# A change to a kernel

A Trainium2 kernel in raw Bass. Each change is traced through the code before it is run; then its result is given, and at the end why.

## The inputs

From the reference program:

~~~python
D_MODEL = 1024
BATCH = 1
SEQ = 256
DEPTH = 2
CHUNK = 64
N_A_LAYERS = DEPTH // 2
N_B_LAYERS = DEPTH - N_A_LAYERS
SSM_EXPAND = 2
D_INNER = SSM_EXPAND * D_MODEL
SSM_HEAD_DIM = 64
SSM_HEADS = D_INNER // SSM_HEAD_DIM
SSM_GROUPS = 8
SSM_HEADS_PER_GROUP = SSM_HEADS // SSM_GROUPS
D_STATE = 128
D_CONV = 4
CONV_DIM = D_INNER + 2 * SSM_GROUPS * D_STATE
D_IN_PROJ = 2 * D_INNER + 2 * SSM_GROUPS * D_STATE + SSM_HEADS
DT_MIN = 1e-3
DT_MAX = 1e-1
SB_HEADS = 16
SB_HEAD_DIM = D_MODEL // SB_HEADS
SB_WIDTH = SB_HEADS * SB_HEAD_DIM
Q_BLOCK = 128
D_FF = 4 * D_MODEL
DEEPNORM_ALPHA = (2 * DEPTH) ** 0.25
DEEPNORM_BETA = (8 * DEPTH) ** -0.25
LN_EPS = 1e-5
RMS_EPS = 1e-5
DEPTH_2 = 1
H_A = 8
HD_A = 64
W_A = H_A * HD_A
MOBA_BLOCK = 256
MOBA_TOPK = 3
Q_CHUNK = 64
NUM_BUCKETS = 32
MAX_EXACT = NUM_BUCKETS // 2
MAX_DISTANCE = 128
H_B = 4
HD_B = 128
W_B = H_B * HD_B
CONV_K = 4
DN_CHUNK = 64
N_GROUPS = 4
EXPERTS_PER_GROUP = 8
TOPK_IN_GROUP = 2
D_FF_EXPERT = 256
def setup_inputs(seed=0):
    out = dict(first_inputs(seed))
    for name, value in second_inputs(seed + 1).items():
        if name != "x":
            out[name + "_2"] = value
    return out
def setup_inputs(seed=0):
    import zlib
    import numpy as np
    out = dict(_drawn_inputs(seed))
    spreads = {}
    factors = {'ssm_conv_b': 3.473,
     'rel_bias_2': 3.225,
     'final_norm_w_2': 7.716,
     'norm1_w_2': 8.0,
     'norm2_w_2': 5.204,
     'b_mod_2': 3.135,
     'onorm_w_2': 8.0,
     'b_rg_2': 8.0,
     'b_re_2': 45.626}
    for name, (base, spread) in spreads.items():
        noise = np.random.default_rng([zlib.crc32(name.encode()), seed]).standard_normal(out[name].shape)
        drawn = base * np.exp(spread * noise) if base else spread * noise
        out[name] = jnp.asarray(drawn.astype(out[name].dtype))
    for name, factor in factors.items():
        out[name] = (out[name] * factor).astype(out[name].dtype)
    return out
~~~

## The kernel

This version passes the check below. Parts that the changes do not touch are left out, as marked.

~~~python
from contextlib import ExitStack
import concourse.bass as bass
from concourse import mybir
F32 = mybir.dt.float32
F32R = mybir.dt.float32r
ACT = mybir.ActivationFunctionType
ALU = mybir.AluOpType
AX_X = mybir.AxisListType.X
P = 128
T = 256
TT = T // P
D = 1024
KD = D // P
ALPHA = 4.0 ** 0.25
# ... lines 15 to 23 left out
SB_PAIRS = 8
EXPERTS = 32
# ... lines 26 to 29 left out
AHEAD = 4
COUNTS = [("in", 24), ("out", 8), ("mod0", 4), ("mlp0", 32), ("mod1", 4), ("k", 4), ("q", 4), ("v", 4), ("o", 4),
          ("mod2", 4), ("mlp1", 32), ("mod3", 4), ("qa", 2), ("ka", 2), ("va", 2), ("conv2", 6), ("zb", 2), ("gate", 8),
          ("mod4", 4), ("up_a", 2), ("up_b", 2), ("wout2", 4), ("mod5", 4), ("moe", 96)]
# ... lines 34 to 58 left out
ROWS_W = _n
SMALL_W = 76
TABLE_W = 384
CROWD = P
MOE_ORDER = [0, 1]
for _e in range(1, 33):
    _g, _n = divmod(_e, 8)
# ... lines 66 to 78 stand in the diff
    return PLACE[name, n]
def gate_up_at(e, half):
    g, n = divmod(e, 8)
    return at("moe", 24 * g + (half if n == 0 else 3 * n - 1 + half))
def down_at(e):
    g, n = divmod(e, 8)
    return at("moe", 24 * g + (3 * n + 4 if n < 7 else 23))
CONV_HALVES = (1, 1, 2, 1, 1, 2, 1, 1)
CONV_IN_HEAD = {1: 1, 2: 2, 4: 3, 5: 4, 7: 5}
def up_at(m, e):
# ... lines 89 to 94 stand in the diff
    eng.wait_ge(sem, value)
class Steps:
    def __init__(self, eng, sem):
        self.eng, self.sem, self.n = eng, sem, 0
    def __call__(self, instruction):
        self.n += 1
        instruction.then_inc(self.sem, 1)
        self.eng.wait_ge(self.sem, self.n)
def build(nc, x, weights, small, consts, levels, onehot, cols, rows, ln_rows, rms_rows, b_mod, rel_bias, out):
    with ExitStack() as ctx:
        def mem(name, kib, shape, dt=F32):
            return nc.alloc_sbuf_tensor_at(name, shape, dt, offset=16512 + int(kib * 1024))
# ... lines 107 to 109 left out
        PS = ctx.enter_context(nc.psum_tensor("banks", [P, 8, 512], F32))
# ... lines 111 to 129 left out
        before = const[:, slice(*CONST["before"])]
# ... lines 131 to 159 left out
        ysq = mem("y_sq", 102, [P, 2, T])
        ysk = [mem(f"y_skip{b}", 200 + b, [P, T]) for b in range(2)]
        rbuf = [mem(f"relu{b}", 160 + 2 * b, [P, 512]) for b in range(2)]
        sbuf = [mem(f"relu_sq{b}", 164 + 2 * b, [P, 512]) for b in range(2)]
        aTh = [mem(f"act_hi{b}", 168 + 2 * b, [P, 2, T], F32R) for b in range(2)]
        aTl = [mem(f"act_lo{b}", 172 + 2 * b, [P, 2, T], F32R) for b in range(2)]
        pre = mem("pre_norm", 176, [P, TT, D])
# ... lines 167 to 177 stand in the diff
        hn0 = mem("normed0", 160, [P, TT, D])
        hn = mem("normed", 128, [P, TT, D])
        qaT = mem("qaT", 160, [P, 4, T])
        kaT = mem("kaT", 164, [P, 4, T])
        va = mem("va", 168, [P, TT, 512])
        zb = mem("z_b", 172, [P, TT, 512])
# ... lines 184 to 245 left out
        S = Signals()
        raw_ready = [S[f"raw_ready{j}"] for j in range(RING)]
        def bank(n, m=1):
# ... lines 249 to 253 left out
        def _(sp):
            sp.dma_start(h[:, :, :], x.rearrange("(t p) d -> p t d", p=P)).then_inc(S["x_in"], 16)
            sp.dma_start(const[:, :], consts).then_inc(S["x_in"], 16)
            for u, (name, n) in enumerate(ORDER):
                if u >= RING:
                    sp.wait_ge(S["unit_done"], u - RING + 1)
# ... lines 260 to 270 left out
        def _(act):
            A = act.activation
            step = Steps(act, S["act_step"])
            def split(u):
                if u >= UNITS:
                    return
                act.wait_ge(raw_ready[u % RING], 16 * (u // RING) + 16)
                A(hi[u % RING][:, :], raw[u % RING][:, :], ACT.Copy).then_inc(S["w_hi_done"], 1)
# ... lines 279 to 288 left out
            def softplus(n, ready, before=0):
                act.wait_ge(S[ready[0]], ready[1])
                step(A(st[:, 0:n], sx[:, 0:n], ACT.Abs))
                A(st[:, 0:n], st[:, 0:n], ACT.Exp, scale=-1.0).then_inc(S[ready[2]], 1)
# ... lines 293 to 298 left out
            A(small_hi[:, :], small_raw[:, :], ACT.Copy).then_inc(S["small_hi_done"], 1)
            A(pick[:, :], const[0:32, 0:32], ACT.Copy).then_inc(S["small_hi_done"], 1)
            A(cc["c"], cc["c"], ACT.Silu)
            for n in range(16):
                act.wait_ge(S["unit_done"], at("in", n) + 1)
# ... lines 304 to 311 left out
            def z_read(n):
                act.wait_ge(S["unit_done"], at("in", 16 + n) + 1)
# ... lines 314 to 320 left out
            A(csT_hi[:, :], PS[0:32, 6, 0:T], ACT.Copy).then_inc(S["csT_done"], 1)
            z_read(1)
            def y_square(g):
                act.wait_ge(S["yg_done"], 2 * g + 2)
                wait(act, S["ms_done"], g)
                A(ysq[:, :, :], zT[:, 2 * g:2 * g + 2, :], ACT.Square).then_inc(S["sq_done"], 1)
            def y_high(g):
                for c in range(2):
                    act.wait_ge(S["yn_done"], 2 * g + c + 1)
                    A(yTh[:, c, g, :], zT[:, 2 * g + c, :], ACT.Copy).then_inc(S["yhi"], 1)
            def decay(hp):
                g = hp // 2
                if hp % 2 == 0:
                    act.wait_ge(S["cb_mm"], g + 1)
                    wait(act, S["m_ready"], 2 * g - 2)
                    A(cbs[g % 2][:, :], PS[:, 0, 0:384], ACT.Copy).then_inc(S["cb_read"], 1)
# ... lines 337 to 351 left out
            def plain_splits(name, count, first=0):
                for n in range(first, first + count):
                    split(at(name, n) + AHEAD)
            def relu(m, e):
                if e < 2:
                    act.wait_ge(*(S["rows_done"], m + 1) if e == 0 else (S["unit_done"], up_at(m, 1) + 1))
                else:
                    act.wait_ge(S["unit_done"], up_at(m, e) + 1)
                A(rbuf[e % 2][:, :], PS[:, e if e < 2 else (e + 2) % 4, :], ACT.Relu).then_inc(S["relu_done"], 1)
            def rows_high(m, t):
                act.wait_ge(S["rows_tr"], 2 * m + t + 1)
                for e in range(2):
                    last = A(aTh[e][:, :, t * P:(t + 1) * P], tr_bank(0, 2 + t)[:, 2 * e:2 * e + 2, :], ACT.Copy)
                last.then_inc(S["act_hi"], 1)
            def mlp(m):
                name = f"mlp{m}"
                def high(e):
                    act.wait_ge(S["sq2_done"], CHUNKS * m + e + 1)
                    act.wait_ge(S["unit_done"], mlp_down_at(m, e - 2) + 1)
                    A(aTh[e % 2][:, :, :], sbuf[e % 2][:, :].rearrange("p (c t) -> p c t", c=2), ACT.Copy
# ... lines 372 to 386 left out
            def mod_read(i, bank):
                for c in range(4):
                    act.wait_ge(S["mod_sum"], 4 * i + c + 1)
                    A(mod[:, 2 * i + c // 2, 512 * (c % 2):512 * (c % 2) + 512], PS[:, bank + c, :], ACT.Copy
                      ).then_inc(S["mod_read"], 1)
            plain_splits("out", 7)
            tile_high(1, 0, 0)
            relu(0, 0)
            tile_high(1, 1, 0)
            rows_high(0, 0)
            plain_splits("out", 1, 7)
            mlp(0)
            tile_high(2, 0, 4)
# ... lines 400 to 426 stand in the diff
                if p >= 1:
                    act.wait_ge(S["att_normed"], p)
# ... lines 429 to 445 stand in the diff
            act.wait_ge(S["h_half"], 12 + 2)
            square(0, 0)
            tile_high(4, 0, 4)
            mod_read(2, 0)
            act.wait_ge(S["h_half"], 16 + 2)
            square(0, 1)
            tile_high(4, 1, 4)
            plain_splits("mlp1", 1, 31)
            plain_splits("va", 1)
            act.wait_ge(S["unit_done"], at("va", 1) + 1)
            for t in range(TT):
                A(va[:, t, :], PS[:, 4 + t, :], ACT.Copy).then_inc(S["v_read"], 1)
            split(at("va", 1) + AHEAD)
            plain_splits("zb", 1)
            act.wait_ge(S["unit_done"], at("zb", 1) + 1)
            for t in range(TT):
                A(zb[:, t, :], PS[:, 6 + t, :], ACT.Silu).then_inc(S["z_done"], 1)
            split(at("zb", 1) + AHEAD)
# ... lines 464 to 467 left out
            for n in range(4):
                u = at(("qa", "ka")[n // 2], n % 2)
                act.wait_ge(S["unit_done"], u + 1)
                A((qaT, kaT)[n // 2][:, 2 * (n % 2):2 * (n % 2) + 2, :],
                  PS[:, n, :].rearrange("p (c t) -> p c t", c=2), ACT.Copy, scale=(0.125, 1.0)[n // 2]
                  ).then_inc(S["qk_read"], 1)
                split(u + AHEAD)
            def conv2_first(n):
                act.wait_ge(S["unit_done"], at("conv2", n) + 1)
                for c in range(2):
                    w = cc["conv2_w"][:, 4 * (2 * n + c) + 3:4 * (2 * n + c) + 4]
                    A(acc2[n % 2][:, c, :], PS[:, 6 + n % 2, c * T:(c + 1) * T], ACT.Copy, scale=w
                      ).then_inc(S["conv_first"], 1)
                split(at("conv2", n) + AHEAD)
# ... lines 482 to 488 left out
            def gate_sigmoid(c):
                act.wait_ge(S["unit_done"], at("gate", 2 * c + 1) + 1)
# ... lines 491 to 493 left out
            def probT(n):
                act.wait_ge(S["att_second"], SB_PAIRS + n + 1)
                wait(act, S["att_values"], SB_PAIRS + n - 1)
                A(pTb[n % 2][:, :], PS[:, 2 + n % 2, 0:384], ACT.Copy).then_inc(S["att_read"], 1)
            def ya_high(p):
                act.wait_ge(S["att_values"], SB_PAIRS + 2 * p + 2)
                A(yaTh[:, p, :], PS[:, 4 + p % 2, 0:T], ACT.Copy).then_inc(S["att_oT_hi"], 1)
            conv2_first(0)
            pending = 0
            for n in range(H_A):
                act.wait_ge(S["att_top"], SB_PAIRS + n + 1)
                wait(act, S["att_second"], SB_PAIRS + n - 1)
# ... lines 506 to 522 left out
            A(ecum, ncum, ACT.Exp, scale=-1.0).then_inc(S["small_act"], 1)
# ... lines 524 to 528 left out
            for t in range(TT):
                act.wait_ge(S["n_tr"], t + 1)
                A(NT[:, 4 * t:4 * t + 4, :], tr_bank(0, 2 + t), ACT.Copy).then_inc(S["n_read"], 1)
            gate_sigmoid(1)
            for m in range(1, 7):
                for t in range(TT):
# ... lines 535 to 537 left out
                    A(Ub[:, 4 * t:4 * t + 4, :], tr_bank(0, t), ACT.Copy).then_inc(S["u_read"], 1)
                split(at("gate", m - 1) + AHEAD)
            for n, dst, b in ((1, vn0, 2), (2, S1, 3), (3, R, 2)):
                act.wait_ge(S["vn_mm"], n)
                A(dst[:, :, :], tr_bank(0, b), ACT.Copy).then_inc(S["vn_sb"], 1)
            act.wait_ge(S["o_mm"], 1)
            A(ob[:, 0, :], PS[:, 4, :], ACT.Copy).then_inc(S["o_part"], 1)
            gate_sigmoid(2)
            act.wait_ge(S["o_mm"], 2)
            A(ob[:, 1, :], PS[:, 5, :], ACT.Copy).then_inc(S["o_part"], 1)
# ... lines 548 to 550 left out
            for t in range(TT):
                act.wait_ge(S["yb_tr"], t + 1)
                A(ybTh[:, :, t * P:(t + 1) * P], tr_bank(0, 4 + t), ACT.Copy).then_inc(S["yb_hi"], 1)
# ... lines 554 to 572 left out
            def moe(nt):
# ... lines 574 to 577 left out
                def silu(e):
                    act.wait_ge(S["unit_done"], gate_up_at(e, 1) + 1)
# ... lines 580 to 582 left out
                def group_high(g, half):
                    act.wait_ge(S["tr_done"], 28 + 2 * g + half + 1)
                    A(hgh[g % 2][:, 4 * half:4 * half + 4, :], tr_bank(0, 7), ACT.Copy).then_inc(S["tr_hi"], 1)
# ... lines 586 to 614 left out
        def _(pe):
# ... lines 616 to 629 left out
            def unit_T(u, xT, outs):
                half_T(u, 0, xT, outs[0])
                half_T(u, 1, xT, outs[1]).then_inc(S["unit_done"], 1)
            def tile_N(u, t, xT, k0, ks, outs, start, stop):
                w = split_unit(u, ks)
                for c in range(4 // ks):
                    for k in range(ks):
                        last = product(outs[c][t], [f(k0 + k)[:, t * P:(t + 1) * P] for f in xT],
                                       [s[:, k, 512 * c:512 * c + 512] for s in w],
                                       start and k == 0, stop and k == ks - 1)
                return last
            def unit_N(u, xT, k0, ks, outs, start, stop, nt=TT):
                for t in range(nt):
                    last = tile_N(u, t, xT, k0, ks, outs, start, stop)
                last.then_inc(S["unit_done"], 1)
            def last_two(part):
                part(0, 0)
                part(1, 0).then_inc(S["tile_done"], 1)
                part(0, 1).then_inc(S["unit_done"], 1)
                part(1, 1).then_inc(S["unit_done"], 1)
# ... lines 650 to 666 left out
            def tiles(*parts):
                return [lambda k, s=s: s[:, k, :] for s in parts]
            hT = tiles(hTh, hTl)
# ... lines 670 to 678 left out
            def z_half(n, c):
# ... lines 680 to 682 left out
                if c == 1:
                    last.then_inc(S["unit_done"], 1)
            for n in range(16):
                wait(pe, S["conv_done"], n - 3)
# ... lines 687 to 702 left out
            for n in range(8):
                wait(pe, S["x_read"], n - 3)
# ... lines 705 to 709 left out
            def scores(g):
                wait(pe, S["cb_read"], g)
# ... lines 712 to 714 left out
            def running(hp):
                wait(pe, S["d_read"], hp - 1)
# ... lines 717 to 721 left out
            def head_y(hp):
                pe.wait_ge(S["m_ready"], hp + 1)
                wait(pe, S["y_read"], hp - 1)
# ... lines 725 to 729 left out
            def group_sums(g):
                pe.wait_ge(S["sq_done"], g + 1)
                wait(pe, S["yn_done"], 2 * g)
# ... lines 733 to 763 left out
            def out_unit(n):
                for t in range(TT):
                    last = out_tile(n, t)
                last.then_inc(S["unit_done"], 1)
# ... lines 768 to 783 left out
            def mlp(m, r, between):
# ... lines 785 to 797 left out
                def up(e):
                    pe.wait_ge(*(S["act_lo"], CHUNKS * m + e - 3) if e in (4, 5) else
                               (S["relu_done"], CHUNKS * m + (2 if e == 3 else e - 3)))
                    unit_T(up_at(m, e), hT, [PS[:, (e + 2) % 4, c * T:(c + 1) * T] for c in range(2)])
                def down_tile(e, t):
                    pe.wait_ge(S["act_lo"], CHUNKS * m + max(e + 1, 2))
                    return tile_N(mlp_down_at(m, e), t, tiles(aTh[e % 2], aTl[e % 2]), 0, 2, outs, e == 0,
                                  e == CHUNKS - 1)
                def down(e):
                    for t in range(TT):
                        last = down_tile(e, t)
                    last.then_inc(S["unit_done"], 1)
# ... lines 810 to 815 left out
                up_tile(0, 1).then_inc(S["unit_done"], 1)
                last = up_tile(1, 1)
                last.then_inc(S["unit_done"], 1)
                pe.wait_ge(S["relu_done"], CHUNKS * m + 1)
                half_T(up_at(m, 2), 0, hT, PS[:, 0, 0:T])
                rows_to_T(1)
                half_T(up_at(m, 2), 1, hT, PS[:, 0, T:2 * T]).then_inc(S["unit_done"], 1)
                wait(pe, S["mod_read"], 8 * m)
# ... lines 824 to 827 left out
                last_two(lambda n, t: down_tile(CHUNKS - 2 + n, t))
            mlp(0, 1, lambda: None)
            def v_tile(n, t):
                pe.wait_ge(S["tr_lo"], 8 + 2 * t + n % 2 + 1)
                return tile_N(at("v", n), t, hT, 4 * (n % 2), 4, [[PS[:, 4 + 2 * (n // 2) + c, :] for c in range(TT)]],
                              n % 2 == 0, n % 2 == 1)
            to_T_tile(2, 0, h, 4, 4)
            v_tile(0, 0)
            v_tile(1, 0)
            pe.wait_ge(S["relu_done"], CHUNKS)
            pe.wait_ge(S["mod_part"], 8)
            mod_sum(0, 0)
            to_T_tile(2, 1, h, 4, 4)
# ... lines 841 to 854 stand in the diff
                    last = mm(o[:, T:T + P], k[:, P:T], r[:, P:T], start=True, stop=True)
                last.then_inc(S["att_scores"], 1)
            def sb_sums(p):
# ... lines 858 to 894 stand in the diff
                mod_sum(1, 4)
            mlp(1, 3, second_sum)
            pe.wait_ge(S["relu_done"], 2 * CHUNKS)
            pe.wait_ge(S["mod_part"], 24)
            mod_sum(2, 0)
            def va_zb_tile(n, t):
                pe.wait_ge(S["tr_lo"], 16 + 2 * t + n % 2 + 1)
                return tile_N(at(("va", "zb")[n // 2], n % 2), t, hT, 4 * (n % 2), 4,
# ... lines 903 to 907 left out
            for n in range(3):
                va_zb_tile(n, 1).then_inc(S["unit_done"], 1)
            va_zb_tile(3, 0)
            va_zb_tile(3, 1).then_inc(S["unit_done"], 1)
            pe.wait_ge(S["v_read"], 4 + 2)
# ... lines 913 to 918 left out
            for n in range(4):
                unit_T(at(("qa", "ka")[n // 2], n % 2), hT, [PS[:, n, c * T:(c + 1) * T] for c in range(2)])
            def conv2_half(i):
# ... lines 922 to 924 left out
                last = half_T(at("conv2", n), c, hT, PS[:, 6 + n % 2, c * T:(c + 1) * T])
                if c == 1:
                    last.then_inc(S["unit_done"], 1)
            def gate_tile(n, t):
# ... lines 929 to 931 left out
                last = tile_N(at("gate", n), t, hT, 4 * (n % 2), 4, [[PS[:, 6 + b, :] for b in range(TT)]], n % 2 == 0,
                              n % 2 == 1)
                if t == 1:
                    last.then_inc(S["unit_done"], 1)
            def s_scores(n):
                p, r = n // 2, slice(64 * (n % 2), 64 * (n % 2) + 64)
                wait(pe, S["att_weight"], SB_PAIRS + 2 * n - 2)
# ... lines 939 to 943 left out
            def s_probT(n):
                pe.wait_ge(S["att_normed"], SB_PAIRS + n + 1)
                wait(pe, S["att_read"], SB_PAIRS + n - 1)
                for c in range(3):
                    last = pe.transpose(tr_bank(0, 2 + n % 2)[:, c, :], prob[n % 2][:, c * P:(c + 1) * P], ident)
                last.then_inc(S["att_second"], 1)
            def s_values(n):
                p = n // 2
                pe.wait_ge(S["att_read"], SB_PAIRS + n + 1)
                wait(pe, S["att_oT_lo"], SB_PAIRS + p - 1)
                o, f = PS[64 * (n % 2):64 * (n % 2) + 64, 4 + p % 2, 0:T], slice(64 * n, 64 * n + 64)
                mm(o, va[:, 0, f], pTb[n % 2][:, 0:T], start=True, stop=False)
                mm(o[:, P:T], va[:, 1, f], pTb[n % 2][:, T:384], start=False, stop=True).then_inc(S["att_values"], 1)
# ... lines 957 to 982 left out
            pe.wait_ge(S["att_oT_lo"], SB_PAIRS + 4)
# ... lines 984 to 1076 left out
                unit_N(at("up_a", n), tiles(yaTh, yaTl), 0, 4, [[PS[:, 2 * n + t, :] for t in range(TT)]], True, True)
            pe.wait_ge(S["yb_lo"], 2)
            pe.wait_ge(S["gate_read"], 8)
            last_two(lambda n, t: tile_N(at("up_b", n), t, tiles(ybTh, ybTl), 0, 4,
                                         [[PS[:, 4 + 2 * n + b, :] for b in range(TT)]], True, True))
            def wout2_tile(n, t):
                pe.wait_ge(S["tr_lo"], 20 + 2 * t + n % 2 + 1)
                return tile_N(at("wout2", n), t, hT, 4 * (n % 2), 4, [[PS[:, 2 * (n // 2) + c, :] for c in range(TT)]],
                              n % 2 == 0, n % 2 == 1)
# ... lines 1086 to 1091 left out
            for n in range(4):
                wout2_tile(n, 1).then_inc(S["unit_done"], 1)
# ... lines 1094 to 1104 left out
            def moe(nt):
# ... lines 1106 to 1131 left out
                def scatter_half(g, t):
                    pe.wait_ge(S["yg_sb"], g + 1)
                    wait(pe, S["sc_read"], 2 * g + t)
# ... lines 1135 to 1157 left out
                for e in range(EXPERTS + 1):
                    g, n = divmod(e, 8)
                    if e < EXPERTS:
                        if nt == 1 and n == 0:
                            pe.wait_ge(S["tr_lo"], 28 + 2 * g + 2)
                        wait(pe, S["gu_done"], e - 1 if nt == 1 else 2 * e)
# ... lines 1164 to 1172 left out
                    if e >= 1:
                        before_g, last_n = divmod(e - 1, 8)
                        if nt == 1 and last_n == 0:
                            wait(pe, S["yg_sb"], before_g)
# ... lines 1177 to 1187 left out
        def _(dve):
            tt, ts, stt = dve.tensor_tensor, dve.tensor_scalar, dve.scalar_tensor_tensor
            step = Steps(dve, S["dve_step"])
            def split(u):
                if u >= UNITS:
                    return
                dve.wait_ge(S["w_hi_done"], u + 1)
                tt(lo[u % RING][:, :], raw[u % RING][:, :], hi[u % RING][:, :].bitcast(F32), ALU.subtract
                   ).then_inc(S["w_lo_done"], 1)
            def tr_low(r, n, bank):
                dve.wait_ge(S["tr_hi"], 4 * r + n + 1)
                a = (slice(None), slice(4 * (n % 2), 4 * (n % 2) + 4), slice(n // 2 * P, (n // 2 + 1) * P))
                tt(hTl[a], tr_bank(n, bank), hTh[a].bitcast(F32), ALU.subtract).then_inc(S["tr_lo"], 1)
# ... lines 1201 to 1246 left out
            tt(csT_lo[:, :], PS[0:32, 6, 0:T], csT_hi[:, :].bitcast(F32), ALU.subtract).then_inc(S["small_read"], 1)
# ... lines 1248 to 1256 left out
            def decay_arg(hp):
                dve.wait_ge(S["csb_done"], hp + 1)
                wait(dve, S["y_done"], hp - 2)
# ... lines 1260 to 1265 left out
            def skip(hp):
                dve.wait_ge(S["y_done"], hp + 1)
                wait(dve, S["yg_done"], hp - 1)
                stt(ysk[hp % 2][:, :], xbcT[:, hp, :], cc["skip"][:, hp:hp + 1], PS[:, 4 + hp % 2, 0:T], ALU.mult,
                    ALU.add).then_inc(S["y_read"], 1)
            def mean_square(g):
                dve.wait_ge(S["ms_done"], g + 1)
                ts(yrs[:, 2 * g:2 * g + 2], PS[:, 6, 0:2], 1.0 / 256, RMS_EPS, ALU.mult, ALU.add
                   ).then_inc(S["ms_read"], 1)
            def y_norm(g):
                dve.wait_ge(S["ms_wide"], g + 1)
                for c in range(2):
                    ct = 2 * g + c
                    stt(zT[:, ct, :], zT[:, ct, :], cc["norm_w"][:, ct:ct + 1], PS[:, 6, T:2 * T], ALU.mult,
                        ALU.mult).then_inc(S["yn_done"], 1)
            def y_low(g):
                for c in range(2):
                    dve.wait_ge(S["yhi"], 2 * g + c + 1)
                    tt(yTl[:, 2 * g + c, :], zT[:, 2 * g + c, :], yTh[:, c, g, :].bitcast(F32), ALU.subtract
# ... lines 1285 to 1308 left out
            def plain_splits(name, count, first=0):
                for n in range(first, first + count):
                    split(at(name, n) + AHEAD)
            def halves():
                return [(c, slice(512 * c, 512 * c + 512)) for c in range(2)]
            def ln_sum(r, t, last_unit, banks):
                dve.wait_ge(*(S["tile_done"], r + 1) if t == 0 else (S["unit_done"], last_unit))
# ... lines 1316 to 1322 stand in the diff
                    last = dve.bn_stats(stats[:, t, c, :], pre[:, t, s])
                step(last)
                step(dve.bn_aggr(mv[:, t, :], stats[:, t, :, :].rearrange("p c s -> p (c s)")))
                ts(veps[:, t:t + 1], mv[:, t, 1:2], LN_EPS, None, ALU.add).then_inc(S["ln_var"], 1)
            def ln_gain(r, t):
                dve.wait_ge(S["row_in"], 16 * r + 16)
                step(stt(pre[:, t, :], pre[:, t, :], mv[:, t, 0:1], ln_row[:, 0, :], ALU.subtract, ALU.mult))
            def ln_bias(r, t):
                dve.wait_ge(S["ln_rstd"], TT * r + t + 1 if r < 3 else 6 + 2 * t + 1)
                for c, s in halves():
                    stt(h[:, t, s], pre[:, t, s], rstd[:, t:t + 1], ln_row[:, 1, s], ALU.mult, ALU.add
                        ).then_inc(S["h_half"], 1)
            def layer_norm(r, last_unit, banks):
                ln_sum(r, 0, last_unit, banks)
# ... lines 1337 to 1339 left out
                ln_sum(r, 1, last_unit, banks)
                tile_low(r + 1, 0, banks)
# ... lines 1342 to 1346 left out
                tile_low(r + 1, 1, banks)
# ... lines 1348 to 1354 left out
            def rows_low(m, t):
                dve.wait_ge(S["act_hi"], CHUNKS * m + t + 1)
                for e in range(2):
                    c = slice(t * P, (t + 1) * P)
                    last = tt(aTl[e][:, :, c], tr_bank(0, 2 + t)[:, 2 * e:2 * e + 2, :], aTh[e][:, :, c].bitcast(F32),
                              ALU.subtract)
                last.then_inc(S["act_lo"], 1)
            def mlp(m, mods):
                name = f"mlp{m}"
                def low(e):
                    dve.wait_ge(S["act_hi"], CHUNKS * m + e + 1)
                    tt(aTl[e % 2][:, :, :], sbuf[e % 2][:, :].rearrange("p (c t) -> p c t", c=2),
                       aTh[e % 2][:, :, :].bitcast(F32), ALU.subtract).then_inc(S["act_lo"], 1)
# ... lines 1368 to 1375 left out
                for e in range(3, CHUNKS):
# ... lines 1377 to 1380 left out
                    for n in (mods[e - 3:e - 2] if e < 8 else mods[5:7] if e == 8 else mods[e - 2:e - 1]):
                        mod_part(n)
# ... lines 1383 to 1385 left out
            def mod_part(n):
# ... lines 1387 to 1389 left out
                for s in range(4):
                    c = 4 * (u % 2) + s
                    last = stt(a, mraw[n % 2][:, s, :], cc["c"][:, c:c + 1], a, ALU.mult, ALU.add)
                    if s < 3:
                        step(last)
                last.then_inc(S["mod_part"], 1)
                dve.wait_ge(S["mod_part"], n + 1)
            plain_splits("out", 7)
            layer_norm(0, at("mlp0"), 0)
            plain_splits("out", 1, 7)
# ... lines 1400 to 1434 stand in the diff
                dve.wait_ge(S["mod_read"], 4 if r == 0 else 12)
                step(stt(mod[:, 3 * r + 1, :], mod[:, 3 * r + 1, :], 1.0, rms_row[r][:, :], ALU.add, ALU.mult))
            def rms_gain(r, t):
                step(tt((hn0, hn)[r][:, t, :], h[:, t, :], mod[:, 3 * r + 1, :], ALU.mult))
            def rms_mean(r, t):
                dve.wait_ge(S["rms_sq"], TT * r + t + 1)
                ts(veps[:, t:t + 1], ms8[:, t:t + 1], 1.0 / D, EPS2, ALU.mult, ALU.add).then_inc(S["ln_var"], 1)
            def rms_shift(r, t):
                dve.wait_ge(S["ln_rstd"], 6 + 2 * t + 2 if r == 0 else 10 + t + 1)
                for c, s in halves():
                    x = (hn0, hn)[r][:, t, s]
                    stt(x, x, rstd[:, t:t + 1], mod[:, 3 * r, s], ALU.mult, ALU.add
                        ).then_inc(S["h_half"], 1)
            norm_gain(0)
            ln_sum(3, 0, at("va"), 4)
# ... lines 1450 to 1455 left out
            ln_sum(3, 1, at("va"), 4)
# ... lines 1457 to 1466 left out
            plain_splits("mlp1", 1, 31)
            plain_splits("va", 2)
            plain_splits("zb", 2)
# ... lines 1470 to 1472 left out
            tt(sx[:, 0:8].rearrange("p (t n) -> p t n", t=TT), bg[:, :, 4:8],
               rr["dt_bias2"].rearrange("p (o n) -> p o n", o=1).to_broadcast([P, TT, 4]), ALU.add
# ... lines 1475 to 1495 left out
            def s_max(n):
                dve.wait_ge(S["att_scores"], SB_PAIRS + n + 1)
# ... lines 1498 to 1500 left out
                ts(nmx[:, 2 * n:2 * n + 2], mx[:, 2 * n:2 * n + 2], -1.0, None, ALU.mult).then_inc(S["att_top"], 1)
            def ya_low(p):
                dve.wait_ge(S["att_oT_hi"], SB_PAIRS + p + 1)
                tt(yaTl[:, p, :], PS[:, 4 + p % 2, 0:T], yaTh[:, p, :].bitcast(F32), ALU.subtract
                   ).then_inc(S["att_oT_lo"], 1)
# ... lines 1506 to 1508 left out
            for n in range(H_A):
                if n < H_A - 1:
                    s_max(n + 1)
                dve.wait_ge(S["att_weight"], SB_PAIRS + 2 * n + 2)
# ... lines 1513 to 1516 left out
                last.then_inc(S["att_normed"], 1)
# ... lines 1518 to 1526 left out
            ts(l2r, PS[:, 0, 0:16], EPS2, None, ALU.add).then_inc(S["l2_ms"], 1)
# ... lines 1528 to 1568 left out
            for t in range(TT):
# ... lines 1570 to 1574 left out
                tt(Xi[:, b, :], wide(ident), Xi[:, b, :], ALU.subtract).then_inc(S["x_upd"], 1)
            for m in range(1, 7):
                for t in range(TT):
# ... lines 1578 to 1581 left out
                    tt(XiT[:, b, :], XiT[:, b, :], tr_bank(0, 4 + t), ALU.subtract).then_inc(S["x_upd"], 1)
# ... lines 1583 to 1598 left out
            ts(rs8, rs8, 1.0 / P, EPS2, ALU.mult, ALU.add).then_inc(S["o_stat"], 1)
# ... lines 1600 to 1603 left out
            tt(ob[:, :, :], ob[:, :, :], zb[:, :, :], ALU.mult).then_inc(S["o_scaled"], 1)
# ... lines 1605 to 1611 left out
            dve.wait_ge(S["unit_done"], at("up_b"))
# ... lines 1613 to 1617 left out
            def mix(t):
                dve.wait_ge(*(S["tile_done"], 5) if t == 0 else (S["unit_done"], at("wout2")))
# ... lines 1620 to 1622 left out
                for c, s in halves():
                    tt(mm_a[:, t, s], mm_a[:, t, s], gate_b[:, t, s], ALU.add).then_inc(S["h_half"], 1)
# ... lines 1625 to 1630 left out
            def residual(t):
                dve.wait_ge(*(S["tile_done"], 6) if t == 0 else (S["unit_done"], at("moe")))
# ... lines 1633 to 1636 left out
                tt(h[:, t, :], h[:, t, :], pre[:, t, :], ALU.add).then_inc(S["res_done"], 1)
# ... lines 1638 to 1675 left out
            tt(rsc[:, 10:12], rsc[:, 10:12], rsc[:, 8:10], ALU.subtract).then_inc(S["rt_max"], 1)
# ... lines 1677 to 1694 left out
            def moe(nt):
                def low(e):
                    dve.wait_ge(S["act_hi"], 32 + e + 1)
                    tt(eTl[e % 2][:, :, 0:nt * P], PS[:, 2, 0:2 * nt * P].rearrange("p (c t) -> p c t", c=2),
                       eTh[e % 2][:, :, 0:nt * P].bitcast(F32), ALU.subtract).then_inc(S["act_lo"], 1)
# ... lines 1700 to 1711 left out
                def group_y(g):
                    dve.wait_ge(S["unit_done"], down_at(8 * g + 7) + 1)
                    tt(yg[:, :].rearrange("p (c n) -> p c n", c=2), PS[:, 3:5, :],
                       mod[:, 5, :].rearrange("p (c n) -> p c n", c=2), ALU.mult).then_inc(S["yg_sb"], 1)
                def add_half(g, t):
                    dve.wait_ge(S["sc_mm"], 2 * g + t + 1)
                    a = h[:, t, :].rearrange("p (c n) -> p c n", c=2)
                    tt(a, a, PS[:, 5:7, :], ALU.add).then_inc(S["sc_read"], 1)
# ... lines 1720 to 1756 left out
                else:
                    dve.wait_ge(S["unit_done"], UNITS)
                    for t in range(TT):
# ... lines 1760 to 1762 left out
                        tt(h[:, t, :], h[:, t, :], pre[:, t, :], ALU.add).then_inc(S["moe_done"], 1)
# ... lines 1764 to 1777 left out
        def _(pool):
# ... lines 1779 to 1803 left out
            def mod_load(n):
                wait(pool, S["mod_part"], n - 1)
# ... lines 1806 to 1812 left out
            def layer_norm(r):
                wait(pool, S["h_half"], 4 * r)
# ... lines 1815 to 1830 left out
            for p in range(SB_PAIRS + 1):
                if p < SB_PAIRS:
                    pool.wait_ge(S["sb_zl"], p + 1)
                    masked(nbuf[p % 2]).then_inc(S["sb_mask"], 1)
                if p >= 1:
                    pool.wait_ge(S["att_weight"], p)
                    masked(wbuf[(p - 1) % 2]).then_inc(S["sb_wm"], 1)
            layer_norm(2)
            pool.wait_ge(S["unit_done"], at("mlp1"))
            for n in range(16, 24):
                mod_load(n)
            pool.wait_ge(S["mod_part"], 24)
# ... lines 1843 to 1858 left out
            pool.wait_ge(S["att_scores"], SB_PAIRS + H_A)
# ... lines 1860 to 1880 left out
            pool.wait_ge(S["unit_done"], at("wout2"))
# ... lines 1882 to 1891 left out
def _pack(np, inputs):
# ... lines 1893 to 1898 left out
    def mlp(w1, w2):
# ... lines 1900 to 1931 left out
    gate, up, down = (inputs[f"w_e_{n}_2"][0].reshape((EXPERTS,) + inputs[f"w_e_{n}_2"].shape[3:])
# ... lines 1933 to 1983 left out
~~~

## The check

Each version is built for the chip and then run in the instruction-level simulator with its race detector on. The run must end, and the outputs must be finite and agree with the reference within bounds. A version can fail by a data race, a semaphore race, a deadlock, NaN or inf, wrong values, a read of memory that it has not written, or a refusal by the build. The simulator fills memory that was never written with NaN and refuses most reads of bytes that still belong to an earlier tile.

## Change 1, to the kernel above

~~~diff
--- before.py
+++ after.py
@@ -66,13 +66,18 @@
     _down = 24 * ((_e - 1) // 8) + (3 * _n + 1 if _n else 23)
     MOE_ORDER += ([24 * _g + max(3 * _n - 1, 0), 24 * _g + max(3 * _n, 1)] if _e < 32 else []) + [_down]
 COUNT = dict(COUNTS)
-GROUPS_IN_ORDER = ("in", "out", "mlp0", "v", "k", "q", "o", "mlp1", "va", "zb", "qa", "ka", "conv2", "gate", "up_a", "up_b",
-                   "wout2")
 MLP_ORDER = [0, 1, 3, 2]
 for _e in range(3, 16):
     MLP_ORDER += [2 * _e - 1, 2 * _e - 2]
 MLP_ORDER += [30, 31]
-ORDER = [(name, n) for name in GROUPS_IN_ORDER for n in (MLP_ORDER if name[:3] == "mlp" else range(COUNT[name]))] + [("moe", n) for n in MOE_ORDER]
+STAGE = {"vkq": [("v", 0), ("v", 1), ("v", 2), ("k", 0), ("q", 0), ("v", 3)] + [(n, k) for k in range(1, 4) for n in ("k", "q")],
+         "o": [("o", n) for n in (0, 2, 1, 3)],
+         "moe": [("moe", n) for n in MOE_ORDER], "mlp0": [("mlp0", n) for n in MLP_ORDER],
+         "mlp1": [("mlp1", n) for n in MLP_ORDER]}
+STAGES_IN_ORDER = ("in", "out", "mlp0", "vkq", "o", "mlp1", "va", "zb", "qa", "ka", "conv2", "gate", "up_a", "up_b",
+                   "wout2", "moe")
+ORDER = [u for name in STAGES_IN_ORDER
+         for u in (STAGE[name] if name in STAGE else [(name, n) for n in range(COUNT[name])])]
 UNITS = len(ORDER)
 PLACE = {u: p for p, u in enumerate(ORDER)}
 def at(name, n=0):
@@ -89,6 +94,9 @@
     return at(f"mlp{m}", max(2 * e - 1, 0))
 def mlp_down_at(m, e):
     return at(f"mlp{m}", 2 * e + 2 if e < CHUNKS - 1 else 31)
+def kq_at(i):
+    return at(("k", "q")[i % 2], i // 2)
+O_BANKS = ((5, 1), (0, 3))
 def wait(eng, sem, value):
     if isinstance(value, int) and value <= 0:
         return
@@ -167,11 +175,11 @@
         kT = mem("kT", 160, [P, 8, T])
         qT = mem("qT", 168, [P, 8, T])
         V = mem("v", 176, [P, TT, D])
-        oTh = mem("oT_hi", 184, [P, 8, T], F32R)
-        oTl = mem("oT_lo", 192, [P, 8, T], F32R)
-        abuf = [mem("soft0", 200, [P, 2, 384]), mem("soft1", 104, [P, 2, 384])]
-        nbuf = [mem(f"neg_log{b}", 107 + 3 * b, [P, 2, 384]) for b in range(2)]
-        wbuf = [mem(f"weight{b}", 113 + 3 * b, [P, 2, 384]) for b in range(2)]
+        oTh = mem("oT_hi", 160, [P, 8, T], F32R)
+        oTl = mem("oT_lo", 168, [P, 8, T], F32R)
+        abuf = [mem("soft0", 200, [P, 2, 384]), mem("soft1", 196, [P, 2, 384])]
+        nbuf = [mem(f"neg_log{b}", 184 + 3 * b, [P, 2, 384]) for b in range(2)]
+        wbuf = [mem(f"weight{b}", 190 + 3 * b, [P, 2, 384]) for b in range(2)]
         mod = mem("mod", 136, [P, 6, D])
         mraw = [mem(f"mod_raw{b}", 184 + 8 * b, [P, 4, 512]) for b in range(2)]
         rms_row = [mem("rms_gain0", 184, [P, D]), mem("rms_gain1", 188, [P, D])]
@@ -400,27 +408,32 @@
             tile_high(2, 1, 4)
             plain_splits("mlp0", 1, 31)
             mod_read(0, 0)
-            for c in range(2):
-                split(at("v", 2 * c) + AHEAD)
+            def v_part(c):
                 act.wait_ge(S["unit_done"], at("v", 2 * c + 1) + 1)
                 for t in range(TT):
                     A(V[:, t, 512 * c:512 * c + 512], PS[:, 4 + 2 * c + t, :], ACT.Copy).then_inc(S["v_read"], 1)
-                split(at("v", 2 * c + 1) + AHEAD)
-            for n in range(8):
-                u = at("k", n) if n < 4 else at("q", n - 4)
-                act.wait_ge(S["unit_done"], u + 1)
-                dst, scale = ((kT, 1.0), (qT, 0.125))[n // 4]
-                A(dst[:, 2 * (n % 4):2 * (n % 4) + 2, :], PS[:, n % 4, :].rearrange("p (c t) -> p c t", c=2),
+            split(at("v", 0) + AHEAD)
+            v_part(0)
+            split(at("v", 1) + AHEAD)
+            split(at("v", 2) + AHEAD)
+            def kq_read(i, bank):
+                act.wait_ge(S["unit_done"], kq_at(i) + 1)
+                dst, scale = ((kT, 1.0), (qT, 0.125))[i % 2]
+                A(dst[:, i // 2 * 2:i // 2 * 2 + 2, :], PS[:, bank, :].rearrange("p (c t) -> p c t", c=2),
                   ACT.Copy, scale=scale).then_inc(S["kq_read"], 1)
-                split(u + AHEAD)
+            for i in range(2):
+                kq_read(i, 2 + i)
+                split(kq_at(i) + AHEAD)
             def o_high(p):
                 act.wait_ge(S["att_values"], p + 1)
-                A(oTh[:, p, :], PS[:, 6 + p % 2, 0:T], ACT.Copy).then_inc(S["att_oT_hi"], 1)
+                A(oTh[:, p, :], PS[:, 4, 0:T], ACT.Copy).then_inc(S["att_oT_hi"], 1)
             for p in range(SB_PAIRS):
                 z = PS[:, 2 * (p % 2):2 * (p % 2) + 2, 0:384]
                 a = abuf[p % 2]
                 act.wait_ge(S["att_scores"], p + 1)
                 wait(act, S["att_top"], p - 1)
+                if p == 1:
+                    act.wait_ge(S["mod_part"], 16)
                 step(A(a[:, :, :], z, ACT.Abs))
                 step(A(a[:, :, :], a[:, :, :], ACT.Exp, scale=-1.0))
                 A(a[:, :, :], a[:, :, :], ACT.Ln, bias=1.0).then_inc(S["att_read"], 1)
@@ -429,17 +442,23 @@
                     A(wbuf[(p - 1) % 2][:, :, :], wbuf[(p - 1) % 2][:, :, :], ACT.Exp).then_inc(S["att_weight"], 1)
                 if p >= 2:
                     o_high(p - 2)
+                if p == 0:
+                    v_part(1)
+                    split(at("v", 3) + AHEAD)
+                split(at("k", 1) + p + AHEAD)
+                if p < 6:
+                    kq_read(2 + p, 5)
             act.wait_ge(S["att_normed"], SB_PAIRS)
             A(wbuf[1][:, :, :], wbuf[1][:, :, :], ACT.Exp).then_inc(S["att_weight"], 1)
             o_high(SB_PAIRS - 2)
             o_high(SB_PAIRS - 1)
-            plain_splits("o", 3)
+            split(at("o", 1) + AHEAD)
             tile_high(3, 0, 0)
             mod_read(1, 4)
             relu(1, 0)
             tile_high(3, 1, 0)
             rows_high(1, 0)
-            plain_splits("o", 1, 3)
+            split(at("o", 3) + AHEAD)
             mlp(1)
             def square(r, t):
                 A(pre[:, t, :], h[:, t, :], ACT.Square, accum_out=ms8[:, t:t + 1]).then_inc(S["rms_sq"], 1)
@@ -841,14 +860,14 @@
             v_tile(2, 0)
             for n in range(3):
                 v_tile(n, 1).then_inc(S["unit_done"], 1)
-            v_tile(3, 0)
-            v_tile(3, 1).then_inc(S["unit_done"], 1)
+            def kq_unit(i, bank):
+                unit_T(kq_at(i), hT, [PS[:, bank, c * T:(c + 1) * T] for c in range(2)])
             pe.wait_ge(S["mod_read"], 4)
-            for n in range(8):
-                wait(pe, S["kq_read"], n - 3)
-                unit_T(at(("k", "q")[n // 4], n % 4), hT, [PS[:, n % 4, c * T:(c + 1) * T] for c in range(2)])
+            kq_unit(0, 2)
+            kq_unit(1, 3)
             def sb_scores(p):
                 wait(pe, S["sb_zl"], p - 1)
+                pe.wait_ge(S["kq_read"], 2 * (p // 2) + 2)
                 for c in range(2):
                     k, r, o = kT[64 * c:64 * c + 64, p, :], qT[64 * c:64 * c + 64, p, :], PS[:, 2 * (p % 2) + c, :]
                     mm(o[:, 0:T], k[:, 0:P], r, start=True, stop=True)
@@ -858,37 +877,50 @@
                 pe.wait_ge(S["sb_mask"], p + 1)
                 wait(pe, S["att_normed"], p)
                 for c in range(2):
-                    o, n = PS[:, 4 + c, :], nbuf[p % 2][:, c, :]
+                    o, n = PS[:, 6 + c, :], nbuf[p % 2][:, c, :]
                     mm(o[:, 0:T], later, n[:, 0:T], start=True, stop=False)
                     mm(o[:, P:T], ones, n[:, T:T + P], start=False, stop=True)
                     last = mm(o[:, T:T + P], later, n[:, T:T + P], start=True, stop=True)
                 last.then_inc(S["att_second"], 1)
             def sb_values(p):
                 pe.wait_ge(S["sb_wm"], p + 1)
-                wait(pe, S["att_oT_lo"], p - 1)
+                wait(pe, S["att_oT_lo"], p)
                 for c in range(2):
-                    o, n, w = PS[64 * c:64 * c + 64, 6 + p % 2, 0:T], 64 * (2 * p + c), wbuf[p % 2][:, c, :]
+                    o, n, w = PS[64 * c:64 * c + 64, 4, 0:T], 64 * (2 * p + c), wbuf[p % 2][:, c, :]
                     mm(o, V[:, 0, n:n + 64], w[:, 0:T], start=True, stop=False)
                     last = mm(o[:, P:T], V[:, 1, n:n + 64], w[:, T:T + P], start=False, stop=True)
                 last.then_inc(S["att_values"], 1)
-            pe.wait_ge(S["kq_read"], 8)
-            pe.wait_ge(S["v_read"], 4)
+            def o_tile(n, t):
+                pe.wait_ge(S["att_oT_lo"], 4 * (n % 2) + 4)
+                return tile_N(at("o", n), t, tiles(oTh, oTl), 4 * (n % 2), 4, [[PS[:, b, :] for b in O_BANKS[n // 2]]],
+                              n % 2 == 0, n % 2 == 1)
             sb_scores(0)
             for p in range(SB_PAIRS):
+                if p == 0:
+                    v_tile(3, 0)
+                    v_tile(3, 1).then_inc(S["unit_done"], 1)
+                    pe.wait_ge(S["v_read"], 2)
+                if p < 6:
+                    wait(pe, S["kq_read"], p + 2)
+                    kq_unit(2 + p, 5)
+                if p == 6:
+                    pe.wait_ge(S["kq_read"], 8)
+                    o_tile(0, 0)
+                if p == 7:
+                    pe.wait_ge(S["sb_zl"], 7)
+                    o_tile(0, 1).then_inc(S["unit_done"], 1)
+                    o_tile(2, 0)
+                if p == 0:
+                    pe.wait_ge(S["v_read"], 4)
+                sb_sums(p)
                 if p < SB_PAIRS - 1:
                     sb_scores(p + 1)
-                sb_sums(p)
                 if p >= 1:
                     sb_values(p - 1)
+            pe.wait_ge(S["sb_zl"], 8)
+            o_tile(2, 1).then_inc(S["unit_done"], 1)
             sb_values(SB_PAIRS - 1)
-            def o_tile(n, t):
-                pe.wait_ge(S["att_oT_lo"], 4 * (n % 2) + 4)
-                return tile_N(at("o", n), t, tiles(oTh, oTl), 4 * (n % 2), 4,
-                              [[PS[:, 2 * (n // 2) + c, :] for c in range(TT)]], n % 2 == 0, n % 2 == 1)
-            for n in range(2):
-                o_tile(n, 0)
-                o_tile(n, 1).then_inc(S["unit_done"], 1)
-            last_two(lambda n, t: o_tile(2 + n, t))
+            last_two(lambda n, t: o_tile(1 + 2 * n, t))
             def second_sum():
                 pe.wait_ge(S["mod_part"], 16)
                 pe.wait_ge(S["att_normed"], SB_PAIRS)
@@ -1316,7 +1348,8 @@
                 if r == 0:
                     dve.wait_ge(S["x_again"], 16)
                 for c, s in halves():
-                    last = stt(pre[:, t, s], h[:, t, s], ALPHA, PS[:, banks + 2 * c + t, :], ALU.mult, ALU.add)
+                    b = O_BANKS[c][t] if r == 2 else banks + 2 * c + t
+                    last = stt(pre[:, t, s], h[:, t, s], ALPHA, PS[:, b, :], ALU.mult, ALU.add)
                 step(last)
             def ln_stats(t):
                 for c, s in halves():
@@ -1400,35 +1433,35 @@
             mlp(0, range(0, 14))
             layer_norm(1, at("v"), 4)
             plain_splits("mlp0", 1, 31)
-            plain_splits("v", 4)
+            plain_splits("v", 3)
             mod_part(14)
-            plain_splits("k", 4)
+            split(at("k") + AHEAD)
             mod_part(15)
-            plain_splits("q", 4)
+            split(at("q") + AHEAD)
             def o_low(p):
                 dve.wait_ge(S["att_oT_hi"], p + 1)
-                tt(oTl[:, p, :], PS[:, 6 + p % 2, 0:T], oTh[:, p, :].bitcast(F32), ALU.subtract
+                tt(oTl[:, p, :], PS[:, 4, 0:T], oTh[:, p, :].bitcast(F32), ALU.subtract
                    ).then_inc(S["att_oT_lo"], 1)
-            for p in range(SB_PAIRS + 1):
-                if p < SB_PAIRS:
-                    z, n = PS[:, 2 * (p % 2):2 * (p % 2) + 2, 0:384], nbuf[p % 2]
-                    dve.wait_ge(S["att_read"], p + 1)
-                    wait(dve, S["att_second"], p - 1)
-                    stt(n[:, :, :], z, 0.0, abuf[p % 2][:, :, :], ALU.max, ALU.add).then_inc(S["att_top"], 1)
-                    dve.wait_ge(S["att_top"], p + 1)
-                    wait(dve, S["att_values"], p - 1)
-                    tt(wbuf[p % 2][:, :, :], z, n[:, :, :], ALU.subtract).then_inc(S["sb_zl"], 1)
-                if p >= 1:
-                    dve.wait_ge(S["att_second"], p)
-                    w = wbuf[(p - 1) % 2][:, :, :]
-                    tt(w, w, PS[:, 4:6, 0:384], ALU.subtract).then_inc(S["att_normed"], 1)
-                if p >= 3:
-                    o_low(p - 3)
-            for p in range(SB_PAIRS - 2, SB_PAIRS):
-                o_low(p)
-            plain_splits("o", 3)
+            for p in range(SB_PAIRS):
+                z, n, w = PS[:, 2 * (p % 2):2 * (p % 2) + 2, 0:384], nbuf[p % 2], wbuf[p % 2][:, :, :]
+                dve.wait_ge(S["att_read"], p + 1)
+                wait(dve, S["att_second"], p - 1)
+                stt(n[:, :, :], z, 0.0, abuf[p % 2][:, :, :], ALU.max, ALU.add).then_inc(S["att_top"], 1)
+                dve.wait_ge(S["att_top"], p + 1)
+                wait(dve, S["att_values"], p - 1)
+                tt(w, z, n[:, :, :], ALU.subtract).then_inc(S["sb_zl"], 1)
+                if p >= 2:
+                    o_low(p - 2)
+                if p == 0:
+                    split(at("v", 3) + AHEAD)
+                split(at("k", 1) + p + AHEAD)
+                dve.wait_ge(S["att_second"], p + 1)
+                tt(w, w, PS[:, 6:8, 0:384], ALU.subtract).then_inc(S["att_normed"], 1)
+            o_low(SB_PAIRS - 2)
+            o_low(SB_PAIRS - 1)
+            split(at("o", 1) + AHEAD)
             layer_norm(2, at("mlp1"), 0)
-            plain_splits("o", 1, 3)
+            split(at("o", 3) + AHEAD)
             mlp(1, range(16, 24))
             def norm_gain(r):
                 dve.wait_ge(S["rms_rows_in"], 32)
~~~

### Trace

1. The diff, in order.
 - Unit order becomes v0 v1 v2 k0 q0 v3 k1 q1 k2 q2 k3 q3 o0 o2 o1 o3. New helpers are `kq_at` and `O_BANKS = ((5,1),(0,3))`.
 - SBUF: `oTh` moves to 160 (over `kT`), `oTl` to 168 (over `qT`), `nbuf` to 184/187, `wbuf` to 190/193, `soft1` to 196. All four buffer moves lie over `mraw` (184 to 200).
 - ScalarE: `v_part`, `kq_read(i, bank)`, an oT read from bank 4, a `mod_part` 16 wait at p=1, and new split places.
 - TensorE: k/q units and the first o tiles sit inside the pair loop; sums move to banks 6,7 and values to bank 4.
 - VectorE: `ln_sum` takes `O_BANKS` for r=2; subtraction of sums moves into the same trip; splits are re-placed.

2. Split sequence. Let V=at("v",0). After mlp0's last split, V+3 is split. ScalarE then does V+4 (v0), V+5 (v1), V+6 (v2), V+7 (k0), V+8 (q0), V+9 (v3), and V+10+p for p=0..7, giving V+10..V+17. `split(at("o",1)+AHEAD)` gives V+18 and `at("o",3)` gives V+19. VectorE does `plain_splits("v", 3)`: V+4..V+6, then V+7, V+8, V+9, V+10..V+17, V+18, V+19. Both are contiguous and equal, so `w_hi_done` counts match. TensorE consumes v0 v1 v2 k0 q0 v3, then kq 2..7 at p=0..5, then o0, o2, o1, o3. This is `ORDER`, so `unit_done` stays a valid position count.

3. Do the new splits deadlock with the ring? `RING` is left out. Take the tightest reading, 4: split(u) then needs unit u-4 done. At ScalarE trip p, V+10+p needs unit V+6+p.
 - p=0: k1, issued by TensorE before `sb_sums(0)`, needing `v_read` 2 and `kq_read` 2, both produced earlier.
 - p=3: q2, issued by `kq_unit(5, 5)` after `kq_read` 5, the last action of ScalarE trip 2.
 - p=6: o0, finished by `o_tile(0, 1)` at TensorE p=7. TensorE must first finish trip 6: `sb_sums(6)` needs `sb_mask` 7, from `sb_zl` 7, from `att_read` 7, which ScalarE trip 6 gives before its split; `sb_values(5)` needs `att_weight` 6 and `att_oT_lo` 5, also fed before the split. `sb_scores(7)` needs `sb_zl` 6. No cycle.
 - p=7: o2, finished after the loop. It needs `sb_values(6)`: `att_weight` 7 and `o_low(5)`, both fed before the split on each engine. `sb_values(7)` comes later. This holds.

4. Trips 0 and 1. TensorE trip 0: scores(0), v3, `v_read` 2, k1 to bank 5, `v_read` 4, sums(0), scores(1). ScalarE trip 0 reads z, then v3, then k1, in TensorE's order. VectorE trip 0 reaches `att_second` 1 after splits V+9 and V+10, which need only that ScalarE trip. Trip 1: q1 waits `kq_read` 3; scores(2) waits `2*(2//2)+2` = 4, supplied by ScalarE trip 1. Its `att_normed` 1 wait is met by VectorE trip 0. VectorE p=2 needs `att_values` 1, from `sb_values(0)` at TensorE p=1. It advances.

5. K/Q readiness. scores(p) reads `kT[:, p]`; slices 2j and 2j+1 come from units k_j and q_j, complete at `kq_read` 2j+2. That is the expression in the code; at p=6 it gives 8.

6. Does oT overwrite live K or Q? `kT` and `oTh` are both [P,8,256] of 4 bytes at 160, so slice p is the same KiB. `o_high(p)` waits `att_values` p+1, whose matmuls follow scores(p) on TensorE; the Trainium skill's TensorE page states that matmuls start and complete in program order. `oTl[:, p]` follows through `att_oT_hi`. Later K slices are untouched.

7. Later users of 160 to 176. `relu(1, 0)` writes `rbuf` at 160 after `rows_done` 2. h tile 1 needs `unit_done` at("mlp1"), but tile 0 needs only `tile_done` 3. mlp1 matmuls are queued behind `last_two`, so their result implies that all o reads finished. This closes too.

8. Scratch over `mraw`. VectorE writes `nbuf`/`wbuf` only after `mod_part(15)`, which ends with its own wait. ScalarE's `soft1` (196 to 199) waits `mod_part` 16; `soft0` at 200 lies outside. `mod_load` 16 follows the pool loop and `unit_done` at("mlp1"). Each `mraw` load is consumed by `mod_part`.

9. Same-engine hazards. `tt(w, w, PS[:, 6:8, ...])` reads the w just written by VectorE. `att_second` p+1 follows `sb_mask` p+1, which follows `sb_zl` p+1, so completion of the write is observed. `nbuf[p%2]` reuse has `att_second` p-1; `wbuf` has `att_values` p-1; `abuf` has `att_top` p-1.

10. PSUM banks.
 - Bank 5: v t=1, freed by `v_read` 2; k/q one at a time by `kq_read` p+2; o0 t=0 after `kq_read` 8.
 - Banks 6,7: v2/v3, freed by `v_read` 4, then sums guarded by `att_normed`.
 - Bank 4: `sb_values(p)` waits `att_oT_lo` p, the VectorE read that follows ScalarE's.
 - Banks 2,3: k0/q0, freed by `kq_read` 2 before scores(1).
 - Banks 0,1: z of pair 6 freed by `sb_zl` 7, then o0 t=1 to bank 1 and o2 t=0 to bank 0. Bank 3 (z of pair 7) waits `sb_zl` 8.
 The open o groups share no bank with another start, so the skill's bit-clearing rule for a bank's first matmul does not bite.

11. LN reads. o0+o1 give columns 0..511 in (5,1); o2+o3 give the rest in (0,3). `O_BANKS[c][t]` matches. Tile 0 is complete at `tile_done` 3: o1 and o3 at t=0. `o_tile(0,0)` waits `att_oT_lo` 4, o1 and o3 wait 8. Tile 1 stays in banks 1 and 3, as for base 0.

12. Could `mod_sum(1, 4)` overwrite bank 5 before `ln_sum(2, 0)` reads it? `second_sum` waits only `mod_part` 16 and `att_normed` 8, neither covering that read. Its call place inside `mlp` is left out. ScalarE does `tile_high(3, 0, 0)` before `mod_read(1, 4)`, which matches a sum after tile 0's transposes. Those need h tile 0, hence the finished read of bank 5. The printed lines show no violation.

13. Weighing. Ordering, counts, aliasing and banks close. The riskiest new access is o0's bank 5, written after `pe.wait_ge(S["kq_read"], 8)` and later reused by the modulation sum, whose place is unseen. The forecast is a pass, with a PSUM race there as the residual risk.

Verdict before the run: it passes the check (chance of passing: 80 in 100).

### Result

The version passed the check. It also gave the right result on a Trainium2 chip.

## Why change 1 passed

A near version failed with a data race:

~~~text
RaceCondition: Single-core race (core 0)
WRITE(raw4_53) without proper synchronization with prior op READ(w_lo4_59) which is PE instruction #1819, but this WRITE is only synchronized with PE instructions through #1805. The current op is SDMA packets on HWDGE queue of SP (qSPDynamicHW) engines 0,1,2,3,4,5,6,7,8,9,10,11,12,13,14,15 (#45 on engine 0).
Prior Instruction I-4469 :  PE Matmult out=[dt.float32@banks_set+2560:[[4096, 128], [1, 512]]] in=[dt.float32r@w_lo4_59_set:[[2048, 128], [1, 512]], dt.float32r@act_hi0_103_set+128:[[512, 128], [1, 128]]] start_tensor_calc=False stop_tensor_calc=False tile_size=(128, 128) tile_position=(0, 0) 
[cut]
~~~

From that version to this one:

~~~diff
--- before.py
+++ after.py
@@ -67,7 +67,12 @@
     MOE_ORDER += ([24 * _g + max(3 * _n - 1, 0), 24 * _g + max(3 * _n, 1)] if _e < 32 else []) + [_down]
 COUNT = dict(COUNTS)
+MLP_ORDER = [0, 1, 3, 2]
+for _e in range(3, 16):
+    MLP_ORDER += [2 * _e - 1, 2 * _e - 2]
+MLP_ORDER += [30, 31]
 STAGE = {"vkq": [("v", 0), ("v", 1), ("v", 2), ("k", 0), ("q", 0), ("v", 3)] + [(n, k) for k in range(1, 4) for n in ("k", "q")],
          "o": [("o", n) for n in (0, 2, 1, 3)],
-         "moe": [("moe", n) for n in MOE_ORDER]}
+         "moe": [("moe", n) for n in MOE_ORDER], "mlp0": [("mlp0", n) for n in MLP_ORDER],
+         "mlp1": [("mlp1", n) for n in MLP_ORDER]}
 STAGES_IN_ORDER = ("in", "out", "mlp0", "vkq", "o", "mlp1", "va", "zb", "qa", "ka", "conv2", "gate", "up_a", "up_b",
                    "wout2", "moe")
~~~

It holds because a place in `ORDER` stands for a count of `unit_done`, and every stage is listed as TensorE finishes its units. SP refills a ring slot after `sp.wait_ge(S["unit_done"], u - RING + 1)`. That is a rule of the code: the count says how many units ended, not which.

The change rebuilds `ORDER` from `STAGE`. The easiest break is to lose the MLP order, since a stage without a key falls back to `range(COUNT[name])`. The lines that prevent it are `MLP_ORDER` and its `"mlp0"` and `"mlp1"` entries. In each MLP, `mlp_down_at` names unit 2 for chunk 0, and `up_at(m, 2)` names unit 3. TensorE issues unit 3 in the prologue, and `MLP_ORDER` starts 0, 1, 3, 2.

The near version lacks those lines, so unit 2 sits ahead of unit 3. Unit 3's increment can then free the slot that unit 2 still needs. The message fits: the SP DMA's write of `raw4_53` is ordered only through PE #1805, while #1819 reads `w_lo4_59` against `act_hi0_103`, a down product. The message does not say which down unit it is. That `raw4` and `w_lo4` share storage follows from the race being reported between them; the lines that place them are left out. The new stages keep the same rule: o is listed 0, 2, 1, 3, as issued.

The trace in hindsight. The forecast was right. Step 2 decided it for the attention stages by matching issue order to `ORDER`, but never checked that `STAGE` keeps `MLP_ORDER`, the fault of the near version.

Step 1 is false: "All four buffer moves lie over `mraw`". Five buffers do: two `nbuf`, two `wbuf` and `soft1`; `oTh` and `oTl` do not.

Step 3 assumed a ring of 4. `raw4` shows at least 5 slots in the near version, which only loosens the waits. Steps 7 and 12 rest on left-out lines for `rows_done` and the place of `second_sum`. The pass settles the bank 5 doubt for the simulator; the chip run only shows a right result.

To carry over. When a change rebuilds the list whose positions serve as semaphore counts, compare every stage of the new list, untouched ones included, with the order in which the consumer finishes its units.
